# A change to a kernel

A Trainium2 kernel in Tile for eight cores. Each change is traced through the code before it is run; then its result is given, and at the end why.

## The inputs

From the reference program:

~~~python
D_MODEL = 1024
BATCH = 1
SEQ = 512
DEPTH = 2
HEAD_DIM = 64
D_MIX = D_MODEL
N_HEADS_A = 4
N_HEADS_B = 4
N_HEADS_C = D_MIX // HEAD_DIM - N_HEADS_A - N_HEADS_B
ROPE_DIM = HEAD_DIM // 4
ROPE_THETA = 500000.0
MOBA_BLOCK = 256
MOBA_TOPK = 3
DSA_TOPK = 256
IDX_HEADS = 8
IDX_DIM = 64
Q_BLOCK = 128
D_FF = 2816
N_MOD = 9
RMS_EPS = 1e-6
NEG = -1e30
kernel_name = "hymba_style_moba_dsa_stickbreaking_macaron"
SPLIT_SIZES = (N_HEADS_A * HEAD_DIM, N_HEADS_A * HEAD_DIM, N_HEADS_A * HEAD_DIM,
               N_HEADS_B * HEAD_DIM, N_HEADS_B * HEAD_DIM, N_HEADS_B * HEAD_DIM,
               IDX_HEADS * IDX_DIM, IDX_DIM, IDX_HEADS,
               N_HEADS_C * HEAD_DIM, N_HEADS_C * HEAD_DIM, N_HEADS_C * HEAD_DIM)
D_IN = sum(SPLIT_SIZES)
_drawn_inputs = setup_float32
def setup_float32(seed: int = 0) -> dict:
    key = jax.random.key(0)
    ks = jax.random.split(key, 12)
    f32 = jnp.float32
    x = jax.random.normal(ks[0], (BATCH, SEQ, D_MODEL), f32)
    c = jax.random.normal(ks[1], (BATCH, D_MODEL), f32)
    w_ada = jax.random.normal(ks[2], (DEPTH, D_MODEL, N_MOD * D_MODEL), f32) * D_MODEL ** -0.5
    b_ada = 0.01 * jax.random.normal(ks[3], (DEPTH, N_MOD * D_MODEL), f32)
    norm_g = 1.0 + 0.02 * jax.random.normal(ks[4], (DEPTH, 3, D_MODEL), f32)
    w_in = jax.random.normal(ks[5], (DEPTH, D_MODEL, D_IN), f32) * D_MODEL ** -0.5
    qk_g = 1.0 + 0.02 * jax.random.normal(ks[6], (DEPTH, 4, HEAD_DIM), f32)
    out_g = 1.0 + 0.02 * jax.random.normal(ks[7], (DEPTH, D_MIX), f32)
    w_out = jax.random.normal(ks[8], (DEPTH, D_MIX, D_MODEL), f32) * D_MIX ** -0.5
    ffn_w1 = jax.random.normal(ks[9], (DEPTH, 2, D_MODEL, D_FF), f32) * D_MODEL ** -0.5
    ffn_w3 = jax.random.normal(ks[10], (DEPTH, 2, D_MODEL, D_FF), f32) * D_MODEL ** -0.5
    ffn_w2 = jax.random.normal(ks[11], (DEPTH, 2, D_FF, D_MODEL), f32) * D_FF ** -0.5
    return {"x": x, "c": c, "w_ada": w_ada, "b_ada": b_ada, "norm_g": norm_g, "w_in": w_in,
            "qk_g": qk_g, "out_g": out_g, "w_out": w_out, "ffn_w1": ffn_w1,
            "ffn_w3": ffn_w3, "ffn_w2": ffn_w2}
def setup_float32(seed=0):
    import zlib
    import numpy as np
    out = dict(_drawn_inputs(seed))
    spreads = {}
    factors = {'b_ada': 2.696, 'norm_g': 2.812, 'qk_g': 8.0, 'out_g': 3.873}
    for name, (base, spread) in spreads.items():
        noise = np.random.default_rng([zlib.crc32(name.encode()), seed]).standard_normal(out[name].shape)
        drawn = base * np.exp(spread * noise) if base else spread * noise
        out[name] = __import__('jax').numpy.asarray(drawn.astype(out[name].dtype))
    for name, factor in factors.items():
        out[name] = (out[name] * factor).astype(out[name].dtype)
    return out
def setup_inputs():
    return {k: jnp.asarray(v).astype(jnp.bfloat16) for k, v in setup_float32(0).items()}
~~~

## The kernel

This version passes the check below. Parts that the changes do not touch are left out, as marked.

~~~python
import numpy as np
import concourse.bass as bass
from concourse import mybir
dt = mybir.dt
AF = mybir.ActivationFunctionType
ALU = mybir.AluOpType
AX = mybir.AxisListType
F32, F32R, BF, F16 = dt.float32, dt.float32r, dt.bfloat16, dt.float16
G8 = [list(range(8))]
ALL = ("core_a", "core_b", "hbm")
MT = ((0, 128), (128, 128), (256, 96))
def input_shard_spec():
    return {
        "x": (None, ALL, None),
        "w_ada": (None, None, ALL),
        "b_ada": (None, ALL),
        "ffn_w1": (None, None, None, ALL),
        "ffn_w3": (None, None, None, ALL),
        "ffn_w2": (None, None, ALL, None),
    }
def _tables():
    pos = np.arange(512, dtype=np.float32)
# ... lines 23 to 32 left out
    swap = np.roll(ident, 64, axis=0)
# ... lines 34 to 36 left out
def kernel(tc, ins, outs):
# ... lines 38 to 49 left out
    with tc.sbuf_pool(name="per", bufs=1) as P, tc.sbuf_pool(name="wk", bufs=1) as W, \
            tc.psum_pool(name="ps", bufs=1) as PS:
        def ps(p=128, n=512, d=F32, hold=False):
            if hold == "pD":
                return PS.tile([p, n], d, name="pD", tag="pD", bufs=1)
            if hold:
                return PS.tile([p, n], d, name="hold", tag="hold", bufs=3)
            return PS.tile([p, n], d, name="ps", tag="ps", bufs=4)
        def warm_clock(bank, n):
            for _ in range(n):
                nc.tensor.matmul(bank[:, 0:512], lhsT=idb[:], rhs=idb[:].unsqueeze(1).to_broadcast([128, 4, 128]), start=True, stop=True)
        def ordered_engines():
            return tc.manual_schedule(engines={mybir.EngineType.PE, mybir.EngineType.DVE, mybir.EngineType.Activation})
        nc.scalar.preload_act_table_set("natural_log_exp_and_others")
        G = nc.gpsimd
        warm = P.tile([128, 2], F32, name="warm")
        G.memset(warm[:], 0.0)
        G.tensor_tensor(out=warm[:, 0:1], in0=warm[:, 1:2], in1=warm[:, 1:2], op=ALU.add)
        ld = nc.scalar
        class Loads:
            hold = None
            def dma_start(self, **kw):
                d = nc.sync.dma_start(**kw)
                if self.hold is not None:
                    tc.add_manual_dep(d.ins, self.hold.ins.name,
                                      mybir.DependencyInfo(mybir.DependencyClass.Sync, mybir.DependencyReason.DATA))
                return d
        wl = Loads()
        cT = P.tile([128, 8], BF, name="cT")
        wl.dma_start(out=cT[:], in_=ins["c"].rearrange("o (r p) -> p (o r)", p=128))
        ada = []
        def load_ada(l):
            t = (P if l else W).tile([128, 8, 1152], BF, name="ada", tag="wq" if l else "ada", bufs=1)
            for j in range(3):
                wl.dma_start(out=t[:, :, 384 * j:384 * j + 384],
                             in_=ins["w_ada"][l, :, 384 * j:384 * j + 384].rearrange("(c p) f -> p c f", p=128))
            ada.append(t)
        load_ada(0)
        xin = W.tile([64, 1024], BF, name="xin", tag="qv")
        ld.dma_start(out=xin[:], in_=ins["x"][0])
        sqc = P.tile([128, 768], F32, name="sqc")
        ld.dma_start(out=sqc[:, 0:256], in_=sq_d[:, 0:256])
        prm = P.tile([128, 128], BF, name="prm")
# ... lines 93 to 96 left out
        idf, ones, mdiag, swap, incl = (sq[:, k, :] for k in range(5))
        idb = P.tile([128, 128], BF, name="idb")
        prm2 = P.tile([16, 128], BF, name="prm2")
        own = P.tile([128, 289], F32, name="own")
        def later_tables():
            wl.dma_start(out=sqc[:, 256:768], in_=sq_d[:, 256:768])
            wl.dma_start(out=own[:], in_=own_d[bass.ds(pid, 1), :, :].rearrange("o p f -> (o p) f"))
            for l in range(2):
                wl.dma_start(out=prm2[4 * l:4 * l + 4, :], in_=ins["out_g"][l, 0:512].rearrange("(r f) -> r f", f=128))
            for h in range(2):
                wl.dma_start(out=prm2[8:10, 64 * h:64 * h + 64], in_=ins["out_g"][:, bass.ds(pid * 64 + 512, 64)])
        cso, mk, par2 = own[:, 0:32], own[:, 32:288], own[:, 288:289]
        qkg = P.tile([128, 2, 4, 64], BF, name="qkg")
        gkb = P.tile([128, 2, 64], BF, name="gkb")
        cb = W.tile([128, 512], F32, name="cb", tag="e", bufs=2)
        hiq = nc.snap(pid // 4)
        def late_loads():
            first = wl.dma_start(out=cb[:], in_=mask_d[bass.ds(pid, 1), :, :].rearrange("o p f -> (o p) f"))
            wl.dma_start(out=qkg[:], in_=ins["qk_g"].rearrange("l f d -> (l f d)").partition_broadcast(128)
                         .rearrange("p (l f d) -> p l f d", l=2, f=4))
            for l in range(2):
                wl.dma_start(out=gkb[:, l, :], in_=ins["qk_g"][l, bass.ds(hiq * 2 + 1, 1), :]
                             .rearrange("o d -> (o d)").partition_broadcast(128))
            return first
        onesr = P.tile([128, 128], F32R, name="onesr")
        eps = P.tile([128, 1], F32, name="eps")
        ffw = {}
        def load_ffn(l, s, hold=None):
            w1 = P.tile([128, 8, 352], BF, name="w1", tag="w1", bufs=2)
# ... lines 126 to 128 left out
            w3 = P.tile([128, 8, 352], BF, name="w3", tag="w3", bufs=2)
            wl.dma_start(out=w3[:], in_=ins["ffn_w3"][l, s].rearrange("(c p) f -> p c f", p=128))
            w2 = P.tile([128, 3, 1024], BF, name="w2", tag="w2", bufs=2)
# ... lines 132 to 139 left out
        def load_att(l):
            wi = ins["w_in"][l].rearrange("(c p) f -> p c f", p=128)
            wq = P.tile([128, 8, 1096], BF, name="wq", tag="wq", bufs=1)
# ... lines 143 to 145 left out
            wk = P.tile([128, 8, 320], BF, name="wk", tag="wkk", bufs=1)
# ... lines 147 to 153 left out
        def load_wo(l):
            wo = P.tile([128, 8, 1024], BF, name="wo", tag="wo", bufs=1)
            wl.dma_start(out=wo[:], in_=ins["w_out"][l].rearrange("(j p) f -> p j f", p=128))
            atw[l] += (wo,)
        def pool_tail():
            return next(i for i in reversed(nc.cur_bb.bb.instructions) if i.engine == mybir.EngineType.Pool)
        def ready_behind(stream, tail):
            tc.hold_ready_signals(G8, tail, stream=stream)
        def allgather(pairs, stream, sems=None):
            with tc.collective(replica_groups=G8, shared_outs=[d for d, _ in pairs], sems=sems or len(pairs), stream=stream) as cc:
                incs = [cc.remote_dma_broadcast_einops(d, s, remote_sem=cc.sems[i], repeat="R p f -> S p R f")
                        for i, (d, s) in enumerate(pairs)]
                for i, (d, s) in enumerate(pairs):
                    cc.wait_inc(cc.sems[i], incs[i], acquire=[d])
        def alltoall(pairs, stream):
            with tc.collective(replica_groups=G8, shared_outs=[d for d, _ in pairs], sems=len(pairs), stream=stream) as cc:
                incs = [cc.remote_dma_broadcast_einops(d, s, remote_sem=cc.sems[i], rearrange="R p S f -> S p R f")
                        for i, (d, s) in enumerate(pairs)]
                for i, (d, s) in enumerate(pairs):
                    cc.wait_inc(cc.sems[i], incs[i], acquire=[d])
        ordered = ordered_engines()
        ordered.__enter__()
        sc = P.tile([128, 8], F32, name="sc")
        schl = P.tile([128, 8, 2], F16, name="schl")
# ... lines 178 to 185 left out
        par, par2x = P.tile([128, 66], F32, name="par"), P.tile([128, 10], F32, name="par2x")
        bada, ng, ogab, ogc = par[:, 0:18], par[:, 18:66], par2x[:, 0:8], par2x[:, 8:10]
        scal, gate, m4, marks = {}, {}, {}, {}
        def modulation_product(l, meanwhile=None):
            mods = P.tile([128, 9], F32, name="mods", tag=f"mods{l}")
            pms = W.tile([128, 9, 2], F32, name="pms", tag="pms", bufs=2)
# ... lines 192 to 202 left out
            def finish():
                if meanwhile is None:
                    nc.scalar.copy(pms[:], pm[:].rearrange("p (j t) -> p j t", t=2))
                nc.vector.tensor_tensor(out=mods[:], in0=pms[:, :, 0], in1=bada[:, 9 * l:9 * l + 9], op=ALU.add)
                nc.vector.tensor_tensor(out=mods[:], in0=mods[:], in1=pms[:, :, 1], op=ALU.add)
                modT = P.tile([128, 72], F32, name="modT", tag=f"modT{l}")
                allgather([(modT[:].rearrange("p (r j) -> p r j", j=9), mods[:])], "ki", 64 if l == 0 else None)
                m4[l] = modT[:].rearrange("p (m c) -> p m c", c=8)
                scal[l] = P.tile([128, 3, 8], F32, name="scal", tag=f"scal{l}")
                gate[l] = P.tile([128, 3, 8], F32, name="gate", tag=f"gate{l}")
            return finish
        def modulation_scales(l, meanwhile=None):
            for s in range(3):
                nc.vector.scalar_tensor_tensor(out=scal[l][:, s, :], in0=m4[l][:, 3 * s + 1, :], scalar=1.0,
                                               in1=ng.rearrange("p (l m c) -> p l m c", l=2, m=3)[:, l, s, :],
                                               op0=ALU.add, op1=ALU.mult)
                if meanwhile is not None and s == 0:
                    for _ in range(2):
                        next(meanwhile)
            for s in range(3):
                nc.vector.tensor_scalar(out=gate[l][:, s, :], in0=m4[l][:, 3 * s + 2, :], scalar1=1.0 if s == 1 else 0.5,
                                        scalar2=None, op0=ALU.mult)
        def rsqrt(dst, src, scale, p=128):
            nc.scalar.activation(dst, src, AF.Ln, scale=scale, bias=eps[0:p])
            nc.scalar.activation(dst, dst, AF.Exp, scale=-0.5)
        def bc(v, n=32):
            return v.unsqueeze(2).to_broadcast([128, 8, n])
        def finish(gen):
            return next(v for v in gen if v is not None)
        def spread(xa, l, s, a, lo, hd=None):
            sh = bc(m4[l][:, 3 * s, :])
            hs = [W.tile([128, 256], F16, name="hx", tag=f"hx{k}{a}", bufs=1) for k in range(2 if lo else 1)]
            gs = [W.tile([128, 8, 256], F16, name="H", tag=f"H{k}{a}", bufs=1) for k in range(2 if lo else 1)]
            def own(k):
                if hd is not None:
                    nc.scalar.copy(hd[:, :, k, 32 * a:32 * a + 32], hs[k][:].rearrange("p (c t) -> p c t", c=8))
# ... lines 239 to 248 left out
        def norm_steps(x, l, s, a, lo=True, hd=None, idle=0):
            x2 = W.tile([128, 8, 32], F32, name="x2", tag=f"o2{a}")
            xs = W.tile([128, 2, 32], F32, name="xs", tag=f"xs{a}")
            xa = W.tile([128, 8, 32], F32, name="xa", tag=f"xa{a}")
            def squares(q):
                g = slice(4 * q, 4 * q + 4)
                nc.scalar.activation(x2[:, g], x[:, g], AF.Square)
                nc.vector.tensor_reduce(out=xs[:, q], in_=x2[:, g].rearrange("p c t -> p t c"), axis=AX.X, op=ALU.add)
            yield squares
            nc.vector.tensor_tensor(out=xa[:], in0=x[:], in1=bc(scal[l][:, s, :]), op=ALU.mult)
            yield
            pn = ps(128, 512 if idle else 32)
            if idle:
                warm_clock(pn, idle)
            for q in range(2):
                nc.tensor.matmul(pn[:, 0:32], lhsT=ones, rhs=xs[:, q], start=q == 0, stop=q == 1)
            rs = W.tile([128, 32], F32, name="rs", tag=f"rs{a}")
            rsqrt(rs[:], pn[:, 0:32], 1.0 / 1024)
            yield
            nc.vector.tensor_tensor(out=xa[:], in0=xa[:], in1=rs[:].unsqueeze(1).to_broadcast([128, 8, 32]), op=ALU.mult)
            yield from spread(xa, l, s, a, lo, hd)
            yield
        xT = []
        def first_norm():
# ... lines 273 to 276 left out
            for a in range(2):
                t_ = P.tile([128, 8, 32], F32, name="xT", tag=f"xT{a}", bufs=2)
                nc.vector.tensor_copy(t_[:], px[:].rearrange("p (c a i) -> p a c i", a=2, i=32)[:, a])
                xT.append(t_)
                x2 = W.tile([128, 8, 32], F32, name="x2", tag=f"o2{a}")
                nc.scalar.activation(x2[:], t_[:], AF.Square)
                xsum.append(W.tile([128, 32], F32, name="xs", tag=f"xs{a}"))
                nc.vector.tensor_reduce(out=xsum[a][:], in_=x2[:].rearrange("p c t -> p t c"), axis=AX.X, op=ALU.add)
            yield
            for a in range(2):
                pn = ps(128, 32)
                nc.tensor.matmul(pn[:], lhsT=ones, rhs=xsum[a][:], start=True, stop=True)
                rs = W.tile([128, 32], F32, name="rs", tag=f"rs{a}")
                rsqrt(rs[:], pn[:], 1.0 / 1024)
                xa = W.tile([128, 8, 32], F32, name="xa", tag=f"xa{a}")
                nc.vector.tensor_tensor(out=xa[:], in0=xT[a][:], in1=rs[:].unsqueeze(1).to_broadcast([128, 8, 32]), op=ALU.mult)
                xr.append(xa)
            yield
# ... lines 295 to 298 left out
            for a in range(2):
                nc.vector.tensor_tensor(out=xr[a][:], in0=xr[a][:], in1=bc(scal[0][:, 0, :]), op=ALU.mult)
                H.append(finish(spread(xr[a], 0, 0, a, True)))
                yield
        def ffn(l, s, H, x, last, then, begun, idle):
            w1, w3, w2 = ffw[l, s]
            nh = 1 if last else 2
            D = BF if last else F32
            rcs = W.tile([128, 4, 9, 128], D, name="rc", tag="ada", bufs=1)
# ... lines 308 to 310 left out
            def up(a, mt, begin=None, between=None, late=None, after=None, idle=0, inside=None):
                o, w = MT[mt]
                pab = ps()
                warm_clock(pab, idle)
                for hi in range(nh):
                    for b, wt in ((0, w1), (1, w3)):
# ... lines 317 to 324 left out
                sa = W.tile([128, 256], F32, name="sa", tag=("kn", "ksq")[(a + mt) % 2])
                nc.vector.tensor_scalar(out=sa[0:w, :], in0=pab[0:w, 0:256], scalar1=-40.0, scalar2=None, op0=ALU.max)
                settle()
                if between is not None:
                    between()
                nc.scalar.activation(sa[0:w, :], sa[0:w, :], AF.Exp, scale=-1.0)
                nc.scalar.activation(sa[0:w, :], sa[0:w, :], AF.Ln, bias=1.0)
                if late is not None:
                    late()
                nc.scalar.activation(sa[0:w, :], sa[0:w, :], AF.Exp, scale=-1.0)
                u1 = W.tile([128, 256], F16, name="u1", tag=("a0", "a1", "ra8", "rb8", "rx8", "ry8")[3 * a + mt])
                def products():
                    nc.vector.tensor_tensor(out=sa[0:w, :], in0=sa[0:w, :], in1=pab[0:w, 0:256], op=ALU.mult)
                    nc.vector.tensor_tensor(out=(u1 if last else sa)[0:w, :], in0=sa[0:w, :], in1=pab[0:w, 256:512], op=ALU.mult)
                if last:
                    us[a].append((u1,))
# ... lines 341 to 346 left out
                u2 = W.tile([128, 256], F16, name="u2", tag=("top", "tsw", "a2", "sh2", "sl2", "ocs")[3 * a + mt])
                us[a].append((u1, u2))
                pend.append(lambda: nc.vector.tensor_tensor(out=u2[0:w, :], in0=sa[0:w, :], in1=u1[0:w, :], op=ALU.subtract))
            pend = []
            def settle():
                while pend:
                    pend.pop(0)()
            def down(a):
                po = [ps(hold=True if g < 3 else "pD") for g in range(4)]
                sds = [W.tile([128, 8, 4, 32], D, name="sd", tag="e", bufs=2) for q in range(2)]
                def mm(g, kts):
                    for c in range(2):
                        ct = 2 * g + c
                        for kt in kts:
                            o, w = MT[kt]
                            for k, u in enumerate(us[a][kt]):
                                nc.tensor.matmul(po[g][:, 256 * c:256 * c + 256], lhsT=w2[0:w, kt, ct * 128:(ct + 1) * 128],
                                                 rhs=u[0:w, :], start=c == 0 and kt == 0 and k == 0,
                                                 stop=c == 1 and kt == 2 and k == nh - 1)
                def store(g):
                    sd = sds[g // 2]
                    for c in range(2):
                        ct = 2 * g + c
                        src = po[g][:, 256 * c:256 * c + 256].rearrange("p (s t) -> p s t", t=32)
                        if c == 0 or (a == 0 and g == 1):
                            nc.scalar.mul(sd[:, :, ct % 4, :], src, gcol[:, ct:ct + 1])
                        else:
                            nc.vector.tensor_scalar(out=sd[:, :, ct % 4, :], in0=src, scalar1=gcol[:, ct:ct + 1], scalar2=None, op0=ALU.mult)
                def send():
                    alltoall([(rcs[:, 2 * a + q, 0:8, :], sd[:].rearrange("p s c t -> p s (c t)")) for q, sd in enumerate(sds)], f"a{a}")
# ... lines 377 to 379 left out
            def gather(a, q):
                rc = rcs[:, 2 * a + q]
                if last:
                    deliver(a, q, x[a], rc)
                    return
                if q == 0:
                    xn[a] = P.tile([128, 8, 32], F32, name="xT", tag=f"xT{a}", bufs=2)
                    steps[a] = then(a, xn[a])
                    squares[a] = next(steps[a])
                dst = xn[a][:, 4 * q:4 * q + 4, :].rearrange("p c t -> p (c t)")
                nc.vector.tensor_reduce(out=dst, in_=rc[:, 0:9, :].rearrange("p r f -> p f r"), axis=AX.X, op=ALU.add)
            def receive(a):
                for q in range(2):
                    squares[a](q)
                next(steps[a])
            ordered = ordered_engines()
            ordered.__enter__()
            def second():
                H[1] = H[1]()
            H = list(H)
            delayed = callable(H[1])
            up(0, 0, begin=second if delayed and s == 1 else None, idle=idle if (l, s) != (0, 0) else 10)
            if (l, s) != (1, 0):
                wl.hold = marks["h"] if delayed else firsts[0]
            begun()
            if not last:
# ... lines 406 to 412 left out
            if (l, s) == (1, 0):
                wl.hold = firsts[k]
                load_wo(1)
            settle()
# ... lines 417 to 428 left out
            def begin():
                parts.extend(down(1))
                for g in range(2):
                    parts[0](g, (0,))
            def first_part():
                for _ in range(2):
                    next(steps[0])
            def second_part():
                next(steps[0])
                settle()
                r.append(finish(steps[0]))
                ready_behind("h1", pool_tail())
# ... lines 441 to 471 left out
            def rest():
                h = finish(steps[1])
                next(steps[1])
                return h
            return [xn[0], xn[1]], r + [rest]
        def rope(eng, t, cs, p, nh, tag):
            a = W.tile([p, nh, 16], F32, name="ra", tag="ra" + tag)
            b = W.tile([p, nh, 16], F32, name="rb", tag="rb" + tag)
            eng.tensor_tensor(out=a[:], in0=t[:, :, 0:16], in1=cs[0], op=ALU.mult)
            eng.tensor_tensor(out=b[:], in0=t[:, :, 0:16], in1=cs[1], op=ALU.mult)
            eng.tensor_tensor(out=t[:, :, 0:8], in0=a[:, :, 0:8], in1=b[:, :, 8:16], op=ALU.subtract)
            eng.tensor_tensor(out=t[:, :, 8:16], in0=a[:, :, 8:16], in1=b[:, :, 0:8], op=ALU.add)
        def attention(l, x, H, hd, last):
            wq, wk, wo = atw[l]
            nh = 1 if last else 2
            cs8 = [cso[:, None, 0:16].to_broadcast([128, 8, 16]), cso[:, None, 16:32].to_broadcast([128, 8, 16])]
            cs1 = [cso[:, None, 0:16], cso[:, None, 16:32]]
            hv = hd[:].rearrange("p c a t -> p c (a t)")
            def ownproj(o, n, idle=0):
                pq = ps()
                warm_clock(pq, idle)
                for ct in range(8):
                    nc.tensor.matmul(pq[:, 0:n], lhsT=hv[:, ct, :], rhs=wq[:, ct, o:o + n], start=ct == 0, stop=ct == 7)
                return pq
            def other_half(pq, n):
                t_ = W.tile([128, 512], F32, name="oh", tag="oh")
                nc.scalar.copy(t_[0:64, 0:n], pq[64:128, 0:n])
                nc.scalar.copy(t_[64:128, 0:n], pq[0:64, 0:n])
                return t_
            def join(dst, pq, t_, n):
                nc.vector.tensor_tensor(out=dst, in0=pq[:, 0:n], in1=t_[:, 0:n], op=ALU.add)
            def proj(pc, a, o, n, parts=(0, 1)):
                pv = pc[0:n, :].rearrange("p (r a i) -> p a r i", a=2, i=32)
                for hi in parts:
                    for ct in range(8):
                        nc.tensor.matmul(pv[:, a], lhsT=wk[:, ct, o:o + n], rhs=H[a][hi][:, :, ct, :], start=hi == 0 and ct == 0,
                                         stop=hi == 1 and ct == 7)
            def split_q(src, eng, meanwhile=lambda n: None):
                d = W.tile([128, 8, 64], F16, name="qd", tag="qd")
                nc.scalar.copy(d[:], src[:])
                meanwhile(2)
                eng.tensor_tensor(out=d[64:128], in0=src[64:128], in1=d[64:128], op=ALU.subtract)
                return d
            def qT(d, tag):
                r = W.tile([128, 8, 2, 64], F16, name="qT", tag="qT" + tag)
                for g in range(2):
                    p_ = ps(128, 512, F16)
                    for h in range(4):
                        for b in range(2):
                            nc.tensor.transpose(p_[64 * b:64 * b + 64, h * 128:(h + 1) * 128], d[:, 4 * g + h, :], idh[:])
                    nc.scalar.copy(r[:, 4 * g:4 * g + 4].rearrange("p h a t -> p (h a t)"), p_[:])
                return r
            ordered = ordered_engines()
            ordered.__enter__()
            pkv, pqv, pkc = ps(), ps(hold=True), ps(hold=True)
            proj(pkv, 0, 0, 128)
            proj(pqv, 0, 128, 128)
# ... lines 529 to 531 left out
            kw = W.tile([128, 72], F32, name="kw", tag="kw")
            join(kw[:], pkw, other_half(pkw, 72), 72)
            rope(nc.vector, kw[:, 0:64].unsqueeze(1), cs1, 128, 1, "1")
            kst = W.tile([64, 128], F16, name="kst", tag="kst")
            nc.vector.tensor_copy(kst[:, 0:64], kw[0:64, 0:64])
            nc.vector.tensor_tensor(out=kst[:, 64:128], in0=kw[0:64, 0:64], in1=kst[:, 0:64], op=ALU.subtract)
            pqi = ownproj(0, 512)
            pk = ps(128, 64, F16)
            nc.tensor.transpose(pk[:], kst[:], idh[0:64, 0:64])
            kio = W.tile([128, 64], F16, name="kio", tag="kio")
            nc.scalar.copy(kio[:], pk[:])
            kia = W.tile([128, 8, 64], F16, name="kia", tag="kia")
            allgather([(kia[:], kio[:])], "ki")
            ready_behind("kv", pool_tail())
            qi = W.tile([128, 8, 64], F32, name="qi", tag="kc")
            join(qi[:].rearrange("p h d -> p (h d)"), pqi, other_half(pqi, 512), 512)
            rope(nc.vector, qi, cs8, 128, 8, "8")
            qid = split_q(qi, nc.vector)
            proj(pkv, 1, 0, 128)
            kv = W.tile([128, 512], F32, name="kv", tag="kv")
            nc.scalar.copy(kv[:], pkv[:])
            proj(pqv, 1, 128, 128, (0,))
            pt_ = ps(hold=True)
            for tt in range(4):
                nc.tensor.transpose(pt_[:, tt * 128:(tt + 1) * 128], kv[:, tt * 128:(tt + 1) * 128], idf)
            pkv = pt_[:].rearrange("p (t a d) -> p t a d", t=4, a=2)
            kn = W.tile([128, 4, 64], F32, name="kn", tag="kn")
            vst = W.tile([128, 4, 2, 65], F16, name="vst", tag="vst")
# ... lines 560 to 562 left out
            ksq = W.tile([128, 4, 64], F32, name="ksq", tag="ksq")
            kms = W.tile([128, 4], F32, name="kms", tag="kms")
            khl = W.tile([128, 4, 2, 64], F16, name="khl", tag="pr0")
            proj(pqv, 1, 128, 128, (1,))
            def keys():
                nc.vector.tensor_tensor(out=kn[:], in0=pkv[:, :, 0, :], in1=gkb[:, l:l + 1, :].to_broadcast([128, 4, 64]), op=ALU.mult)
                nc.scalar.activation(ksq[:], pkv[:, :, 0, :], AF.Square)
                nc.scalar.copy(vst[:, :, 0, 0:64], pkv[:, :, 1, :])
                nc.vector.tensor_reduce(out=kms[:], in_=ksq[:], axis=AX.X, op=ALU.add)
                nc.vector.tensor_tensor(out=vst[:, :, 1, 0:64], in0=pkv[:, :, 1, :], in1=vst[:, :, 0, 0:64], op=ALU.subtract)
                yield
                rsqrt(kms[:], kms[:], 1.0 / 64)
                yield
                nc.vector.tensor_tensor(out=kn[:], in0=kn[:], in1=kms[:].unsqueeze(2).to_broadcast([128, 4, 64]), op=ALU.mult)
                yield
                rope(nc.vector, kn, [csk[:, :, 0:16], csk[:, :, 16:32]], 128, 4, "4")
# ... lines 579 to 583 left out
            acc = W.tile([128, 256], F32, name="acc", tag="acc")
            kif = kia[:].rearrange("p r t -> p (r t)")
            for h2 in range(4):
# ... lines 587 to 593 left out
                rl = W.tile([128, 512], F32, name="rl", tag="rl", bufs=2)
                nc.scalar.activation(rl[:], pl[:], AF.Relu)
                next(kg)
                for h in range(2):
                    hh_ = h2 * 2 + h
                    nc.vector.scalar_tensor_tensor(out=acc[:], in0=rl[:, h * 256:(h + 1) * 256], scalar=kw[:, 64 + hh_:65 + hh_],
                                                   in1=mk if hh_ == 0 else acc[:], op0=ALU.mult, op1=ALU.add)
            sfull = W.tile([128, 512], F32, name="sfull", tag="sfull")
            for a in range(2):
                for b in range(2):
                    nc.sync.dma_start(out=sfull[64 * a:64 * a + 64, 256 * b:256 * b + 256], in_=acc[64 * b:64 * b + 64, :])
            top = W.tile([128, 128], F32, name="top", tag="top")
            wrk = W.tile([128, 256], F32, name="wrk", tag="wrk")
            def selection():
                cur = acc
                for r in range(16):
                    nc.vector.max(out=top[:, 8 * r:8 * r + 8], in_=cur[:])
                    yield
                    if r < 15:
                        nc.vector.match_replace(out=wrk[:], in_to_replace=top[:, 8 * r:8 * r + 8], in_values=cur[:], imm_value=-3e38)
                        cur = wrk
                        yield
            sel = selection()
            def tk(n):
                for _ in range(n):
                    next(sel, None)
            proj(pkc, 1, 256, 64)
            nc.vector.tensor_tensor(out=khl[:, :, 1, :], in0=kn[:], in1=khl[:, :, 0, :], op=ALU.subtract)
            pqa = ownproj(584, 512)
            qv = W.tile([128, 512], F32, name="qv", tag="qv")
            nc.scalar.mul(qv[0:64, :], pqv[0:64, :], 0.125)
            nc.scalar.copy(qv[64:128, :], pqv[64:128, :])
            qc = qv[0:64]
            kc = W.tile([64, 512], F32, name="kc", tag="kc")
            nc.scalar.copy(kc[:], pkc[0:64, :])
            Z = [ps(hold=True) for _ in range(3)]
            ZW = (512, 512, 256)
            blk = ((0, 0, 512), (1, 0, 384), (2, 0, 256), (1, 384, 128))
            def zi(i, tiles, lo=0, n=None):
                g, o, w = blk[i]
                return tiles[g][:, o + lo:o + (w if n is None else lo + n)]
            def qk(i, stop):
                return nc.tensor.matmul(zi(i, Z), lhsT=kc[:, 128 * i:128 * i + 128], rhs=qc[:, 128 * i:512], start=i != 3, stop=stop)
            for i in (1, 3, 2, 0):
                qk(i, i != 1)
            E, SH, SL = {}, {}, {}
            def soft(g, k):
                w = ZW[g]
                if k == 0:
                    E[g] = W.tile([128, 512], F32, name="e", tag="rl" if g == 2 else "e", bufs=2)
                e = E[g][:, 0:w]
                if k == 0:
                    nc.scalar.activation(e, Z[g][:, 0:w], AF.Abs)
                elif k == 1:
                    nc.scalar.activation(e, e, AF.Exp, scale=-1.0)
                else:
                    nc.scalar.activation(e, e, AF.Ln, bias=1.0)
            def plus(g):
                w, e = ZW[g], E[g]
                nc.vector.scalar_tensor_tensor(out=e[:, 0:w], in0=Z[g][:, 0:w], scalar=0.0, in1=e[:, 0:w], op0=ALU.max, op1=ALU.add)
                for i in range(4):
                    if blk[i][0] == g:
                        o = blk[i][1]
                        with tc.issue_after(kv_sent):
                            G.tensor_tensor(out=e[:, o:o + 128], in0=e[:, o:o + 128], in1=mdiag, op=ALU.mult)
            def high(g):
                w = ZW[g]
                SH[g] = W.tile([128, w], BF, name="sh", tag=f"sh{g}")
                SL[g] = W.tile([128, w], F16, name="sl", tag=f"sl{g}")
                nc.scalar.copy(SH[g][:], E[g][:, 0:w])
            def low(g):
                w = ZW[g]
                with tc.issue_after(kv_sent):
                    return G.tensor_tensor(out=SL[g][:], in0=E[g][:, 0:w], in1=SH[g][:], op=ALU.subtract)
            pk2 = ps(128, 512, F16)
            for tt in range(4):
# ... lines 670 to 672 left out
            kTo = W.tile([128, 512], F16, name="kTo", tag="pr1")
            nc.scalar.copy(kTo[:], pk2[:])
            KV = W.tile([128, 8, 1032], F16, name="KV", tag="ada", bufs=1)
# ... lines 676 to 679 left out
            pvc = ps()
            warm_clock(pvc, 14)
            for tt in range(4):
                mark = nc.tensor.transpose(pvc[:, tt * 64:(tt + 1) * 64], qv[64:128, tt * 128:(tt + 1) * 128], sq[64:128, 0, 64:128])
            qao = other_half(pqa, 512)
            tk(6)
            plus(1)
            qa = W.tile([128, 8, 64], F32, name="qa", tag="qa")
            join(qa[:].rearrange("p h d -> p (h d)"), pqa, qao, 512)
            qg = W.tile([128, 8, 64], F32, name="qg", tag="kv")
            with tc.issue_after(kv_sent):
                for g in range(2):
                    G.tensor_tensor(out=qg[:, 4 * g:4 * g + 4, :], in0=qa[:, 4 * g:4 * g + 4, :],
                                    in1=qkg8[:, l, g:g + 1, :].to_broadcast([128, 4, 64]), op=ALU.mult)
            tk(1)
            for k in range(3):
                soft(2, k)
            plus(2)
            tk(2)
            soft(0, 0)
            high(1)
            low(1)
            tk(2)
            soft(0, 1)
            high(2)
            low(2)
            tk(1)
            soft(0, 2)
            plus(0)
            tk(2)
            high(0)
            split_0 = low(0).ins
            tk(2)
            qsq = W.tile([128, 8, 64], F32, name="qsq", tag="qsq")
            nc.scalar.activation(qsq[:], qa[:], AF.Square)
            vc = W.tile([128, 2, 4, 2, 64], F16, name="vc", tag="vc")
            vb = pvc[:, 0:256].rearrange("p (t d) -> p t d", t=4).unsqueeze(2).to_broadcast([128, 4, 2, 64])
            nc.scalar.copy(vc[:, 0], vb)
            nc.vector.tensor_tensor(out=vc[:, 1, :, 0], in0=vb[:, :, 0], in1=vc[:, 0, :, 0], op=ALU.subtract)
            qms = W.tile([128, 8], F32, name="qms", tag="qms")
            nc.vector.tensor_reduce(out=qms[:], in_=qsq[:], axis=AX.X, op=ALU.add)
            with tc.issue_after(split_0):
                rope(G, qg, cs8, 128, 8, "8")
            rsqrt(qms[:], qms[:], 1.0 / 64)
            nc.scalar.copy(vc[:, 1, :, 1], vc[:, 1, :, 0])
            tk(2)
            A = {}
            for g in (2, 1, 0):
                for i in range(4):
                    if blk[i][0] != g:
                        continue
                    qk(i, False)
                    nc.tensor.matmul(zi(i, Z, 0, 128), lhsT=idb[:], rhs=nmask[:], start=False, stop=False)
                    for k, S in enumerate((SH, SL)):
                        nc.tensor.matmul(zi(i, Z), lhsT=inclb[:], rhs=zi(i, S), start=False, stop=k == 1 and i == 3)
                        for j in range(i + 1, 4):
                            nc.tensor.matmul(zi(i, Z, 128 * (j - i)), lhsT=nones[:], rhs=zi(j, S), start=False, stop=k == 1 and j == 3 and i != 1)
                A[g] = W.tile([128, ZW[g]], F16, name="a", tag=f"a{g}")
                nc.scalar.activation(A[g][:], Z[g][:, 0:ZW[g]], AF.Exp)
            nc.vector.tensor_tensor(out=qg[:], in0=qg[:], in1=qms[:].unsqueeze(2).to_broadcast([128, 8, 64]), op=ALU.mult)
            qad = split_q(qg, nc.vector, tk)
            po = ps(hold="pD")
            def out_c(i):
                for hi in range(2):
                    nc.tensor.matmul(po[:, 128 * i:512], lhsT=vc[:, hi, i].rearrange("p a d -> p (a d)"), rhs=zi(i, A),
                                     start=False, stop=i == 0 and hi == 1)
            nc.tensor.matmul(po[:], lhsT=zerob[:], rhs=SH[1][:], start=True, stop=False)
            for i in (2, 1, 3):
                out_c(i)
            qaT = qT(qad, "a")
            out_c(0)
            tk(8)
            osq = W.tile([64, 512], F32R, name="osq", tag="qsq")
            nc.scalar.activation(osq[:], po[0:64, :], AF.Square)
            oT = W.tile([128, 2, 4, 64], F16, name="oT", tag="oT")
            bb_ = W.tile([128, 512], BF, name="bb", tag="bb")
            def logits(j, hold):
                pS = ps(hold=hold)
                for h2 in range(2):
                    for hi in range(2):
                        nc.tensor.matmul(pS[64 * h2:64 * h2 + 64, :], lhsT=qaT[:, 2 * j + h2, hi, :], rhs=Ka[:, 2 * j + h2, :],
                                         start=hi == 0, stop=False)
                return pS
            def bias(j, pS, table):
                nc.tensor.matmul(pS[:], lhsT=idb[:], rhs=table[:], start=False, stop=True)
            def softmax(j, pS):
                nm = W.tile([128, 1], F32, name="nm", tag="nm", bufs=2)
                nc.vector.tensor_reduce(out=nm[:], in_=pS[:], axis=AX.X, op=ALU.max, negate=True)
                pr = W.tile([128, 512], F16, name="pr", tag=f"pr{j % 2}")
                nc.scalar.activation(pr[:], pS[:], AF.Exp, bias=nm[:])
                return pr
            def weights(j, pr):
                pT = ps(128, 512, F16)
                for kt in range(4):
                    nc.tensor.transpose(pT[:, kt * 128:(kt + 1) * 128], pr[:, kt * 128:(kt + 1) * 128], idh[:])
                pt = W.tile([128, 4, 2, 64], F16, name="pt", tag=f"xa{j % 2}")
                nc.scalar.copy(pt[:].rearrange("p a b c -> p (a b c)"), pT[:])
                return pt
            def values(pO, j, pt):
                for h2 in range(2):
                    h = 2 * j + h2
                    for kt in range(4):
                        for hi in range(2):
                            o_ = (kt * 2 + hi) * 65
                            nc.tensor.matmul(pO[0:64, (h % 4) * 65:(h % 4) * 65 + 65], lhsT=pt[:, kt, h2, :], rhs=Va[:, h, o_:o_ + 65],
                                             start=kt == 0 and hi == 0, stop=kt == 3 and hi == 1)
            o2 = W.tile([64, 8, 64], F32, name="o2", tag="qa")
            oms = W.tile([64, 8], F32, name="oms", tag="oms")
            osu = W.tile([64, 8], F32, name="osu", tag="osu")
            def heads4(pO):
                return pO[0:64, 0:260].rearrange("p (h d) -> p h d", d=65)
            def squares(gB, pO):
                g = slice(4 * gB, 4 * gB + 4)
                nc.scalar.activation(o2[:, g], heads4(pO)[:, :, 0:64], AF.Square)
                nc.scalar.activation(osu[:, g], heads4(pO)[:, :, 64], AF.Square, scale=8e-3)
            def project(rhs, start, stop):
                for ct in range(8):
                    for k, (j, v) in enumerate(rhs):
                        nc.tensor.matmul(pD[:, ct * 64:(ct + 1) * 64], lhsT=wo[:, j, ct * 128:(ct + 1) * 128], rhs=v,
                                         start=start and ct == 0 and k == 0,
                                         stop=stop and ct == 7 and k == len(rhs) - 1)
            tk(99)
            S = {0: logits(0, False)}
            pr = {}
            bias(0, S[0], cbb)
            pm_ = ps(hold=True)
            nc.tensor.matmul(pm_[:], lhsT=onesr[0:64, :], rhs=osq[:], start=True, stop=True)
            S[1] = logits(1, False)
            bias(1, S[1], cbb)
            psw = ps(128, 128, hold=True)
            nc.tensor.matmul(psw[:], lhsT=swap, rhs=top[:], start=True, stop=True)
            for j in (2, 3):
                S[j] = logits(j, True)
            tsw = W.tile([128, 128], F32, name="tsw", tag="tsw")
            thr = W.tile([128, 1], F32, name="thr", tag="thr")
            rc_ = W.tile([128, 512], F32, name="rcs", tag="kv")
            rsqrt(rc_[:], pm_[:], 1.0 / 64)
            oc = W.tile([128, 8, 64], F32, name="oc", tag="e", bufs=2)
            pr[0] = softmax(0, S[0])
            nc.vector.tensor_tensor(out=tsw[:], in0=psw[:], in1=top[:, ::-1], op=ALU.max)
            nc.vector.tensor_reduce(out=thr[:], in_=tsw[:], axis=AX.X, op=ALU.min)
            nc.vector.tensor_scalar(out=thr[:], in0=thr[:], scalar1=-1e29, scalar2=None, op0=ALU.max)
            nc.vector.tensor_scalar(out=bb_[:], in0=sfull[:], scalar1=thr[:], scalar2=-1e30, op0=ALU.is_lt, op1=ALU.mult)
            pt = {0: weights(0, pr[0])}
            for j in (2, 3):
                bias(j, S[j], bb_)
            pO = {0: ps(hold=True)}
            values(pO[0], 0, pt[0])
            pr[1] = softmax(1, S[1])
            nc.vector.scalar_tensor_tensor(out=oc[:].rearrange("p r t -> p (r t)"), in0=po[:], scalar=ogp[:, l:l + 1], in1=rc_[:],
                                           op0=ALU.mult, op1=ALU.mult)
            ohl = W.tile([128, 8, 2, 64], F16, name="ohl", tag="kc")
            nc.scalar.copy(ohl[:, :, 0, :], oc[:])
            pt[1] = weights(1, pr[1])
            values(pO[0], 1, pt[1])
            pr[2] = softmax(2, S[2])
            nc.vector.tensor_tensor(out=ohl[:, :, 1, :], in0=oc[:], in1=ohl[:, :, 0, :], op=ALU.subtract)
            ocr = W.tile([128, 8, 2, 64], F16, name="ocr", tag="qTi")
            alltoall([(ocr[:].rearrange("p r a t -> p r (a t)"), ohl[:].rearrange("p r a t -> p r (a t)"))], "a0")
            oc_sent = pool_tail()
            for st in ("h0", "h1", "a0", "ki", "kv"):
                ready_behind(st, oc_sent)
            pr[3] = softmax(3, S[3])
            for j in (2, 3):
                pt[j] = weights(j, pr[j])
            squares(0, pO[0])
            pO[1] = ps(hold=True)
            for j in (2, 3):
                values(pO[1], j, pt[j])
            ocs = W.tile([128, 4, 2, 64], F16, name="ocs", tag="ocs")
            ocv = ocr[:].rearrange("p (m b) a t -> p m b a t", b=2)
            nc.vector.tensor_tensor(out=ocs[:], in0=ocv[:, :, 0], in1=ocv[:, :, 1], op=ALU.add)
            pD = ps(hold="pD")
            project([(4 + m, ocs[:, m, hi, :]) for m in range(4) for hi in range(nh)], True, False)
            squares(1, pO[1])
            for gB in range(2):
                g = slice(4 * gB, 4 * gB + 4)
                nc.vector.tensor_reduce(out=oms[:, g], in_=o2[:, g], axis=AX.X, op=ALU.add)
                nc.vector.tensor_tensor(out=oms[:, g], in0=oms[:, g], in1=osu[:, g], op=ALU.add)
            of = None if last else W.tile([128, 4, 64], F32, name="of", tag="qd")
            pOT = [None, None]
            def scales(gB):
                g = slice(4 * gB, 4 * gB + 4)
                nc.scalar.activation(oms[:, g], oms[:, g], AF.Ln, scale=1.0 / 64)
                nc.scalar.activation(oms[:, g], oms[:, g], AF.Exp, scale=-0.5)
                nc.vector.tensor_tensor(out=o2[:, g], in0=heads4(pO[gB])[:, :, 0:64],
                                        in1=oms[:, g].unsqueeze(2).to_broadcast([64, 4, 64]), op=ALU.mult)
                pOT[gB] = ps(128, 128)
                for j in range(2):
                    nc.tensor.transpose(pOT[gB][:, 64 * j:64 * j + 64], o2[:, 4 * gB + 2 * j:4 * gB + 2 * j + 2, :].rearrange("p a b -> p (a b)"),
                                        idf[0:64, 0:64])
            def gains(gB, hi):
                r = slice(2 * gB, 2 * gB + 2)
                og = ogab[:, 4 * l + 2 * gB:4 * l + 2 * gB + 2].unsqueeze(2).to_broadcast([128, 2, 64])
                src = pOT[gB][:].rearrange("p (j t) -> p j t", t=64)
                if hi == 0:
                    nc.vector.tensor_tensor(out=oT[:, 0, r], in0=src, in1=og, op=ALU.mult)
                else:
                    nc.vector.tensor_tensor(out=of[:, r], in0=src, in1=og, op=ALU.mult)
                    nc.vector.tensor_tensor(out=oT[:, 1, r], in0=of[:, r], in1=oT[:, 0, r], op=ALU.subtract)
            def project_pair(gB, hi):
                project([(j, oT[:, hi, j, :]) for j in (2 * gB, 2 * gB + 1)], False, gB == 1 and hi == nh - 1)
# ... lines 882 to 890 left out
            xn = [P.tile([128, 8, 32], F32, name="xT", tag=f"xT{a}", bufs=2) for a in range(2)]
            n = [norm_steps(xn[a], l, 2, a, lo=not last, idle=0 if a or l == 0 else 5) for a in range(2)]
            sqs = [next(n_) for n_ in n]
            def gated(a):
                nc.vector.tensor_tensor(out=xn[a][:], in0=pD3[:, :, 32 * a:32 * a + 32], in1=bc(gate[l][:, 1, :]), op=ALU.mult)
            def residual(a):
                nc.vector.tensor_tensor(out=xn[a][:], in0=xn[a][:], in1=x[a][:], op=ALU.add)
            if l == 0:
                wl.hold = mark
                load_ffn(0, 1)
                load_ada(1)
# ... lines 902 to 917 left out
            def rest():
                h = finish(n[1])
                next(n[1])
                return h
# ... lines 922 to 924 left out
        def late_consts():
# ... lines 926 to 930 left out
            nc.vector.tensor_scalar(out=qkg8[:], in0=qkg[:].rearrange("p l (g k) d -> p l g k d", k=2)[:, :, :, 0, :], scalar1=0.125,
                                    scalar2=None, op0=ALU.mult)
            nc.vector.tensor_copy(cbb[:], cb[:])
            nc.vector.tensor_copy(inclb[:], incl)
            nc.vector.tensor_scalar(out=nmask[:], in0=mdiag, scalar1=1e30, scalar2=-1e30, op0=ALU.mult, op1=ALU.add)
            nc.vector.memset(nones[:], -1.0)
            nc.vector.memset(zerob[:], 0.0)
            nc.vector.tensor_scalar(out=ogp[:], in0=ogc, scalar1=par2, scalar2=None, op0=ALU.mult)
        idh = P.tile([128, 128], F16, name="idh")
        qkg8 = P.tile([128, 2, 2, 64], F32, name="qkg8")
        inclb = P.tile([128, 128], BF, name="inclb")
        nmask = P.tile([128, 128], BF, name="nmask")
        nones = P.tile([128, 128], BF, name="nones")
        zerob = P.tile([128, 128], BF, name="zerob")
        ogp = P.tile([128, 2], F32, name="ogp")
        cbb = P.tile([128, 512], BF, name="cbb")
        quarters = []
        def deliver(a, q, x, rc):
            pf = ps()
            warm_clock(pf, 8 if a == 1 and q == 0 else 0)
            pf = pf[:, 0:128]
            nc.tensor.matmul(pf[:], lhsT=x[:, 4 * q:4 * q + 4, :].rearrange("p c t -> p (c t)"), rhs=idf, start=True, stop=False)
            for r in range(8):
                nc.tensor.matmul(pf[:], lhsT=rc[:, r, :], rhs=idb[:], start=False, stop=r == 7)
            xo = W.tile([32, 4, 128], BF, name="xo", tag=f"xo{q}", bufs=2)
# ... lines 956 to 960 left out
            xall = P.tile([32, 8, 512], BF, name="xall", tag=("wq", "wo", "w1", "w3")[2 * a + q], bufs=1 if a == 0 else 2)
# ... lines 962 to 966 left out
        H = []
        fn = first_norm()
        next(fn)
        def start():
            modulation_product(0, fn)()
            modulation_scales(0, fn)
            ordered.__exit__(None, None, None)
            wl.hold = marks["mods"]
        load_ffn(0, 0, start)
        for l in range(2):
            last = l == 1
            hd = W.tile([128, 8, 2, 64], F16, name="hd", tag="hd0")
            def begun():
                if l == 0:
                    late_loads()
                    load_att(0)
                    load_wo(0)
            xT, H = ffn(l, 0, H, xT, False, lambda a, x_: norm_steps(x_, l, 1, a, hd=hd), begun, 0)
            xT, mark, H = attention(l, xT, H, hd, last)
            if l == 1:
                wl.hold = mark
                load_ffn(l, 1)
            def begun():
                if l == 0:
                    load_ffn(1, 0)
                    load_att(1)
# ... lines 993 to 996 left out
~~~

## The check

Each version is built for the chip and then run in the instruction-level simulator with its race detector on. The run must end, and the outputs must be finite and agree with the reference within bounds. A version can fail by a data race, a semaphore race, a deadlock, NaN or inf, wrong values, a read of memory that it has not written, or a refusal by the build. The simulator fills memory that was never written with NaN and refuses most reads of bytes that still belong to an earlier tile. Tile gives a tile its slot at its first write; tiles of one tag take their slots in the order in which the code first writes them, while other ready work may be reordered; a deadlock over slots is found when the kernel is built.

## Change 1, to the kernel above

~~~diff
--- before.py
+++ after.py
@@ -734,10 +734,11 @@
                         nc.tensor.matmul(zi(i, Z), lhsT=inclb[:], rhs=zi(i, S), start=False, stop=k == 1 and i == 3)
                         for j in range(i + 1, 4):
                             nc.tensor.matmul(zi(i, Z, 128 * (j - i)), lhsT=nones[:], rhs=zi(j, S), start=False, stop=k == 1 and j == 3 and i != 1)
+                if g == 0:
+                    nc.vector.tensor_tensor(out=qg[:], in0=qg[:], in1=qms[:].unsqueeze(2).to_broadcast([128, 8, 64]), op=ALU.mult)
+                    qad = split_q(qg, nc.vector, tk)
                 A[g] = W.tile([128, ZW[g]], F16, name="a", tag=f"a{g}")
                 nc.scalar.activation(A[g][:], Z[g][:, 0:ZW[g]], AF.Exp)
-            nc.vector.tensor_tensor(out=qg[:], in0=qg[:], in1=qms[:].unsqueeze(2).to_broadcast([128, 8, 64]), op=ALU.mult)
-            qad = split_q(qg, nc.vector, tk)
             po = ps(hold="pD")
             def out_c(i):
                 for hi in range(2):
@@ -748,7 +749,7 @@
                 out_c(i)
             qaT = qT(qad, "a")
             out_c(0)
-            tk(8)
+            tk(5)
             osq = W.tile([64, 512], F32R, name="osq", tag="qsq")
             nc.scalar.activation(osq[:], po[0:64, :], AF.Square)
             oT = W.tile([128, 2, 4, 64], F16, name="oT", tag="oT")
@@ -798,7 +799,6 @@
                         nc.tensor.matmul(pD[:, ct * 64:(ct + 1) * 64], lhsT=wo[:, j, ct * 128:(ct + 1) * 128], rhs=v,
                                          start=start and ct == 0 and k == 0,
                                          stop=stop and ct == 7 and k == len(rhs) - 1)
-            tk(99)
             S = {0: logits(0, False)}
             pr = {}
             bias(0, S[0], cbb)
@@ -806,39 +806,45 @@
             nc.tensor.matmul(pm_[:], lhsT=onesr[0:64, :], rhs=osq[:], start=True, stop=True)
             S[1] = logits(1, False)
             bias(1, S[1], cbb)
-            psw = ps(128, 128, hold=True)
-            nc.tensor.matmul(psw[:], lhsT=swap, rhs=top[:], start=True, stop=True)
             for j in (2, 3):
                 S[j] = logits(j, True)
-            tsw = W.tile([128, 128], F32, name="tsw", tag="tsw")
-            thr = W.tile([128, 1], F32, name="thr", tag="thr")
             rc_ = W.tile([128, 512], F32, name="rcs", tag="kv")
-            rsqrt(rc_[:], pm_[:], 1.0 / 64)
+            nc.scalar.activation(rc_[:], pm_[:], AF.Ln, scale=1.0 / 64)
+            pr[0] = softmax(0, S[0])
+            nc.scalar.activation(rc_[:], rc_[:], AF.Exp, scale=-0.5)
+            tk(2)
+            pt = {0: weights(0, pr[0])}
+            pr[1] = softmax(1, S[1])
             oc = W.tile([128, 8, 64], F32, name="oc", tag="e", bufs=2)
-            pr[0] = softmax(0, S[0])
-            nc.vector.tensor_tensor(out=tsw[:], in0=psw[:], in1=top[:, ::-1], op=ALU.max)
-            nc.vector.tensor_reduce(out=thr[:], in_=tsw[:], axis=AX.X, op=ALU.min)
-            nc.vector.tensor_scalar(out=thr[:], in0=thr[:], scalar1=-1e29, scalar2=None, op0=ALU.max)
-            nc.vector.tensor_scalar(out=bb_[:], in0=sfull[:], scalar1=thr[:], scalar2=-1e30, op0=ALU.is_lt, op1=ALU.mult)
-            pt = {0: weights(0, pr[0])}
-            for j in (2, 3):
-                bias(j, S[j], bb_)
-            pO = {0: ps(hold=True)}
-            values(pO[0], 0, pt[0])
-            pr[1] = softmax(1, S[1])
             nc.vector.scalar_tensor_tensor(out=oc[:].rearrange("p r t -> p (r t)"), in0=po[:], scalar=ogp[:, l:l + 1], in1=rc_[:],
                                            op0=ALU.mult, op1=ALU.mult)
             ohl = W.tile([128, 8, 2, 64], F16, name="ohl", tag="kc")
             nc.scalar.copy(ohl[:, :, 0, :], oc[:])
-            pt[1] = weights(1, pr[1])
-            values(pO[0], 1, pt[1])
-            pr[2] = softmax(2, S[2])
-            nc.vector.tensor_tensor(out=ohl[:, :, 1, :], in0=oc[:], in1=ohl[:, :, 0, :], op=ALU.subtract)
+            with tc.issue_after(split_0):
+                G.tensor_tensor(out=ohl[:, :, 1, :], in0=oc[:], in1=ohl[:, :, 0, :], op=ALU.subtract)
             ocr = W.tile([128, 8, 2, 64], F16, name="ocr", tag="qTi")
             alltoall([(ocr[:].rearrange("p r a t -> p r (a t)"), ohl[:].rearrange("p r a t -> p r (a t)"))], "a0")
             oc_sent = pool_tail()
             for st in ("h0", "h1", "a0", "ki", "kv"):
                 ready_behind(st, oc_sent)
+            pO = {0: ps(hold=True)}
+            values(pO[0], 0, pt[0])
+            tk(99)
+            pt[1] = weights(1, pr[1])
+            psw = ps()
+            warm_clock(psw, 3)
+            nc.tensor.matmul(psw[:, 0:128], lhsT=swap, rhs=top[:], start=True, stop=True)
+            values(pO[0], 1, pt[1])
+            warm_clock(ps(), 4)
+            tsw = W.tile([128, 128], F32, name="tsw", tag="tsw")
+            thr = W.tile([128, 1], F32, name="thr", tag="thr")
+            nc.vector.tensor_tensor(out=tsw[:], in0=psw[:, 0:128], in1=top[:, ::-1], op=ALU.max)
+            nc.vector.tensor_reduce(out=thr[:], in_=tsw[:], axis=AX.X, op=ALU.min)
+            nc.vector.tensor_scalar(out=thr[:], in0=thr[:], scalar1=-1e29, scalar2=None, op0=ALU.max)
+            nc.vector.tensor_scalar(out=bb_[:], in0=sfull[:], scalar1=thr[:], scalar2=-1e30, op0=ALU.is_lt, op1=ALU.mult)
+            for j in (2, 3):
+                bias(j, S[j], bb_)
+            pr[2] = softmax(2, S[2])
             pr[3] = softmax(3, S[3])
             for j in (2, 3):
                 pt[j] = weights(j, pr[j])
~~~

### Trace

1. The hunks, in order.
 - Hunk 1 moves the `qg` product and `split_q(qg, nc.vector, tk)` into the `g == 0` trip, ahead of the `A[0]` Exp. It touches qg (tag kv), d (tag qd) and the DVE and ACT order.
 - Hunk 2 changes `tk(8)` to `tk(5)`.
 - Hunk 3 drops `tk(99)` from before `logits(0, False)`.
 - Hunk 4 moves psw from tag hold to tag ps and adds seven warm-up matmuls. It replaces `rsqrt(rc_[:], pm_[:], 1.0 / 64)` by a separate Ln and Exp around softmax(0). It moves softmax(1), oc, ohl and the alltoall earlier, puts the low half of ohl on Pool, and moves the top/tsw/thr/bb_ chain after them.

2. Is `qad` always bound in hunk 1? The loop runs g = 2, 1, 0, and the new block follows the i loop of the g = 0 trip, so it runs once. On ACT the order is now Exp A[2], Exp A[1], copy d, Exp A[0]. The copy waits for the DVE product, which needs qms (an earlier ACT rsqrt) and the Pool rope. The rope is behind `split_0`, which needs `high(0)`, an earlier ACT copy. None of these needs A[0]. On PE, `out_c(2)`, `out_c(1)` and `out_c(3)` use A[2] and A[1]; `qT` reads d; `out_c(0)` uses A[0]. There is no cycle.

3. Is the selection finished before its reader? The generator yields 16 + 15 = 31 times. Up to split_q the calls are 6+1+2+2+1+2+2+2+2 = 20. The new `tk(5)` makes 25, `tk(2)` makes 27, and `tk(99)` takes the last 4. `matmul(psw[:, 0:128], lhsT=swap, rhs=top[:]...)` comes after `tk(99)` in the code, so all of top has been written and Tile's dependency covers the crossing from DVE to PE. bb_ is written before `bias(j, S[j], bb_)`, and softmax(2) now comes after both.

4. Hold slots (3 banks). Z frees three through the A Exps. pm_, S[2] and S[3] take them. pO[0] takes the slot of pm_, whose only reader is the Ln on ACT, issued before softmax(0). pO[1] takes the slot of S[2] or S[3], whose readers are in softmax(2) and softmax(3), both before it. psw no longer competes here, so demand falls.

5. Ps slots (4 banks). The two p_ tiles of qT, then S[0] and S[1], fill four. pT0 and pT1 reuse the p_ slots after their ACT copies. psw can take S[0]'s slot after softmax(0), and the warm-up tile S[1]'s after softmax(1). pT2 follows pT0. Each releasing reader is earlier in its engine's order than what waits for it.

 PE order: logits, pm_, S1, S2, S3, pT0, values 0, pT1, psw, values 1, warm, bias.
 ACT order: Ln, pr0, Exp rc_, pt0, pr1, ohl high, pt1, pr2.
 DVE order: nm0, two selection steps, nm1, oc, the rest of the selection, tsw, thr, bb_, nm2.
 Following the edges gives no cycle: pT1 needs pr1, pr1 needs nm1, and nm1 needs S[1], which PE finished before pT0.

6. Does the warm-up spoil psw? `warm_clock(psw, 3)` writes columns 0:512 with start and stop true, then the swap product writes 0:128 with start true. By the Trainium skill's PSUM page, first_mm clears the bank's bits and overwrites, and matmuls land in issue order. tsw reads 0:128 only. Values 0 and values 1 write another bank; each head's group of eight matmuls ends before the next head's start, so clearing bits harms no open group. `warm_clock(ps(), 4)` writes a tile that nothing reads.

7. SBUF tags. rc_ (tag kv) follows qg, whose last reader is the split_q subtraction. oc (tag e) follows E[0] and E[1], read last by `low`. ohl (kc) follows kc, whose last qk is in the A loop. pr[2] (pr0) follows the transposes of pr[0]; pt[2] (xa0) follows values 0. nm has two buffers, and nm2 comes after the Exp that reads nm0. Every one of these is emitted earlier.

8. New Pool operand: `G.tensor_tensor(out=ohl[:, :, 1, :], in0=oc[:], in1=ohl[:, :, 0, :]...)`. All three are SBUF, so the rule that Pool cannot reach PSUM is kept. oc is written by DVE, ohl high by ACT, and both are tracked by Tile. The alltoall reads ohl as its source, so it waits for Pool's write. `issue_after(split_0)` orders it behind an instruction already traced.

9. Now the split rsqrt. The removed helper is `nc.scalar.activation(dst, src, AF.Ln, scale=scale, bias=eps[0:p])`. The replacement is `nc.scalar.activation(rc_[:], pm_[:], AF.Ln, scale=1.0 / 64)`, with no bias. RMS_EPS is therefore gone from the head-C norm. The other Ln without a bias, in `scales`, has its epsilon from osu: (8e-3)² = 64e-6, and over 64 that is 1e-6. Does pm_ get such a term? It is ones times osq, with osq the Square of po, and nothing else is added.

10. Can po be zero in a column? Rows of Z are keys and columns are queries. `nmask = mdiag * 1e30 - 1e30` masks each diagonal block, and e is multiplied by mdiag. Query 0 sees only key block 0, `zi(0, ...)`. If mdiag is strict (key below query), all of column 0 is -1e30, Exp gives 0, and po column 0 is exactly 0. If mdiag includes the diagonal, column 0 is sigmoid(z)·v and the mean square is likely far above 1e-6.

11. Following the strict case: osq = 0, pm_ = 0, Ln(0) = -inf, Exp(-0.5 · -inf) = +inf. Then oc = po · ogp · rc_ = 0 · inf = NaN, which the alltoall carries into the projection. With eps the same column gave 0 · 1000 = 0. In the inclusive case the change likely only moves values by about 1e-6 relative.

12. mdiag is built in `_tables`, in lines left out. Stick-breaking attention is commonly defined over earlier keys only, and the table beside it is named `incl`, a contrast that would fit a strict mdiag. That is a leaning and no proof.

13. Weighing. Orders, slots, banks and the selection count all close. The one open fault is the lost epsilon, which on a strict mask gives inf and NaN in the first query column on every schedule. On an inclusive mask the version would likely pass. The printed lines lean modestly to the strict form, so the forecast is NaN or inf, held with moderate confidence.

Verdict before the run: it produces NaN or inf (chance of passing: 45 in 100).

### Result

The version produced NaN or inf.

~~~text
concourse.bass_interp.WorkerFailure: Worker process crashed during simulation: 3 (exit code 1), 4 (exit code 1)
Worker 3 raised bass_rust.NonfiniteError: dt.float32@hold_1363_set:[[512, 128], [1, 512]]_acted has 128 nonfinite elements, 0.1953125%
(The other workers' errors are in this exception's `raised`, and on stderr.)
~~~

## Trying a fix

Steps 9 and 11 found it. The message's [512, 128] by [1, 512] hold tile fits `pm_`; 128 nonfinite elements, 0.1953125% of 65536, are one column over 128 partitions, as `Ln` of zero without bias gives. The repair restores `eps`; `scales` has its own term in `osu`.

~~~diff
--- before.py
+++ after.py
@@ -810,5 +810,5 @@
                 S[j] = logits(j, True)
             rc_ = W.tile([128, 512], F32, name="rcs", tag="kv")
-            nc.scalar.activation(rc_[:], pm_[:], AF.Ln, scale=1.0 / 64)
+            nc.scalar.activation(rc_[:], pm_[:], AF.Ln, scale=1.0 / 64, bias=eps[:])
             pr[0] = softmax(0, S[0])
             nc.scalar.activation(rc_[:], rc_[:], AF.Exp, scale=-0.5)
~~~

With `bias=eps[:]` an all-zero column gives Ln of a positive epsilon, so the later Exp is finite and `oc` is zero there, as before the change. The split Ln and Exp keep their places and no tile or slot is added. The remaining risk is a fault behind the early stop: the earlier alltoall and its ready signals. Step 8 closes the alltoall's source, so a pass is likely. Chance of passing: 90 in 100.

The patched version passed the check.

The run confirms that the lost bias was the only fault the check found: with `bias=eps[:]` the version passes on the simulator, though the patched version was not run on a chip. The patch cures the fault and gives up no part of the change, as the Ln and Exp stay apart. That `eps` holds a positive value rests on left-out lines; the pass fits it.

## Why change 1 failed

The rule is in the code: where an Ln's input can be exactly zero, as in `rsqrt`, the input must be kept above zero, here by an epsilon, through the bias or already in the sum.

If a chip's Ln gives -inf at 0, the code's arithmetic harms it as well, with a NaN column sent by the alltoall (not run); the Trainium skill's ScalarE page gives Exp of +inf as +inf.

The trace in hindsight. The forecast was right, though it left 45 in 100 for a pass. Step 9 decided it, by comparing the helper with its unrolled copy and checking that `pm_` gets no other term. Steps 10 and 11 carry it to Ln(0) = -inf, and they hold. So do the counts of steps 3 and 9 on the printed lines: 31 yields, 20 taken through `split_q`, then 25, 27 and the last 4; (8e-3)² / 64 = 1e-6.

Step 12 leaned on the name `incl` because `mdiag` is built in left-out lines. The message supports the strict reading, since one nonfinite column fits a fully masked query. The NaN of step 11 lies after the point where the check most likely stopped. The failing message comes from the simulator, so the build had found no deadlock over the slots of steps 4, 5 and 7; the patched version keeps the orders and slots of steps 2 to 8 and passed.

To carry over. When a helper call such as `rsqrt` is unrolled so its halves can be moved apart, compare every argument with the helper's body, and ask whether a masked row or column can make the Ln input exactly zero.
